# A change to a kernel

A Trainium2 kernel in raw Bass. Each change is traced through the code before it is run; then its result is given, and at the end why.

## The inputs

From the reference program:

~~~python
D_MODEL = 1024
BATCH = 1
SEQ = 128
DEPTH = 2
DEC_BATCH = 1
DEC_SEQ = 256
PAST_LEN = 128
GRID_W = 64
N_BRANCH = 3
D_A = D_MODEL // 2
N_A = 64
H_A = D_A // N_A
W_LORA = 64
A_LORA = 64
G_LORA = 128
D_B = D_MODEL // 2
DH_B = 64
H_B = D_B // DH_B
NA_KH = 8
NA_KW = 16
D_C = D_MODEL // 2
DH_C = 64
H_C = D_C // DH_C
RET_CHUNK = 64
D_FF = 2816
ROPE_BASE = 10000.0
QBLOCK = 128
RWKV_COLS = 3 * D_A + W_LORA + A_LORA + G_LORA
NA_COLS = 3 * D_B
RET_COLS = 4 * D_C
GATE_COLS = N_BRANCH * D_MODEL
IN_COLS = RWKV_COLS + NA_COLS + RET_COLS + GATE_COLS
NEG_BIG = -1e9
RWKV_LN_EPS = 64e-5
RET_GN_EPS = 1e-5
F32 = jnp.float32
kernel_name = 'hybrid_rwkv7_natten_retention_diffusion_step'
~~~

The reference program's inputs, by name, type and shape:

~~~text
x_prompt: float32 [1, 128, 1024]
x_sample: float32 [1, 256, 1024]
cache_na_k: float32 [1, 2, 8, 128, 64]
cache_na_v: float32 [1, 2, 8, 128, 64]
state_rwkv: float32 [1, 2, 2, 8, 64, 64]
state_ret: float32 [1, 2, 2, 8, 64, 64]
c: float32 [1, 1024]
c_ctx: float32 [1024]
ada_w: float32 [2, 1024, 6144]
ada_b: float32 [2, 6144]
norm_mix_pre: float32 [2, 1024]
norm_mix_post: float32 [2, 1024]
norm_ffn_pre: float32 [2, 1024]
norm_ffn_post: float32 [2, 1024]
w_in: float32 [2, 1024, 8448]
rwkv_conv: float32 [2, 3, 1792]
rwkv_w0: float32 [2, 2, 512]
rwkv_w_up: float32 [2, 2, 64, 512]
rwkv_a0: float32 [2, 2, 512]
rwkv_a_up: float32 [2, 2, 64, 512]
rwkv_g_up: float32 [2, 128, 512]
rwkv_k_k: float32 [2, 512]
rwkv_k_a: float32 [2, 512]
rwkv_r_k: float32 [2, 8, 64]
rwkv_ln_g: float32 [2, 512]
rwkv_ln_b: float32 [2, 512]
na_rpb: float32 [2, 8, 15, 31]
ret_decay: float32 [2, 2, 8]
ret_gn: float32 [2, 512]
w_o_rwkv: float32 [2, 512, 1024]
w_o_na: float32 [2, 512, 1024]
w_o_ret: float32 [2, 512, 1024]
w_out: float32 [2, 1024, 1024]
ffn_up: float32 [2, 1024, 5632]
ffn_conv: float32 [2, 3, 5632]
ffn_down: float32 [2, 2816, 1024]
~~~

## The kernel

This version passes the check below. Parts that the changes do not touch are left out, as marked.

~~~python
from contextlib import ExitStack
import concourse.bass as bass
from concourse import mybir
F32 = mybir.dt.float32
F32R = mybir.dt.float32r
U32 = mybir.dt.uint32
ALU = mybir.AluOpType
ACT = mybir.ActivationFunctionType
AX = mybir.AxisListType
P = 128
D = 1024
KT = D // P
DEPTH = 2
SEQ, DEC = 128, 256
GAP = SEQ
LAT = SEQ + 2
TP = LAT + DEC
TT = [0, LAT, LAT + P]
CH = 64
PAIRS = 4
FT = 22
DECAY_C = 0.6065306597126334
RING = 5
LEVELS = 6
STREAMS = [(0, 1, 0, SEQ), (1, 2, LAT, TP)]
# ... lines 26 to 28 left out
PAIR_BLOCKS = 10 + 8
# ... lines 30 to 33 left out
BLOCKS = DOWN0 + FT
PRM = {}
NPRM = 0
# ... lines 37 to 41 left out
PK = {}
NPK = 0
# ... lines 44 to 47 left out
CN = {}
NCN = 0
# ... lines 50 to 54 left out
PER = {
# ... lines 56 to 71 left out
    def __init__(self, handle):
        self.h = handle
        self.n = 0
    def by(self, ins, k=1):
        ins.then_inc(self.h, k)
        self.n += k
        return self.n
class Lane:
    def __init__(self, eng, step, z_free):
        self.eng, self.step, self.z_free = eng, step, z_free
    def do(self, ins, sig=None, free=None):
        if free is not None:
            ins.then_inc(self.z_free[free % 2], 1)
            self.last = self.z_free[free % 2], free // 2 + 1
        else:
            sig = sig or self.step
            self.last = sig.h, sig.by(ins)
    def settle(self):
        self.eng.wait_ge(*self.last)
def trunk(nc, xin, wstream, prm_d, pk_d, cc_d, const_d, x_out, nak, nav, srw, srt):
    ctx = ExitStack()
    with ctx:
        def sb(name, cols, dt=F32):
            return ctx.enter_context(nc.sbuf_tensor(name, [P, cols], dt))
        const = sb("const", NCN)
        xres = sb("xres", KT * TP)
# ... lines 98 to 104 left out
        rstd = sb("rstd", TP + 6)[:, 0:TP]
        WORK = 6 * 1024 + 2 * (KT + FT) * TP + 200
        work_at = nc.sbuf_base
        work = sb("work", WORK)
        part = nc.alloc_sbuf_tensor_at("part", [P, WORK], F32R, offset=work_at)
        psz = ctx.enter_context(nc.psum_tensor("psz", [P, 2, 512], F32))
        psw = ctx.enter_context(nc.psum_tensor("psw", [P, 6, 512], F32))
        def cv(name, n, a=0):
            return const[:, CN[name] + a:CN[name] + a + n]
# ... lines 114 to 120 left out
        def par(name, i):
            return prm[:, PRM[name] + i:PRM[name] + i + 1]
        taken = [0]
        def sm(n):
            taken[0] += n
            assert taken[0] <= 384
            return small[:, taken[0] - n:taken[0]]
        mod = sm(96).rearrange("p (m s) -> p m s", s=2)
        scale1 = sm(16).rearrange("p (m s) -> p m s", s=2)
        scale2 = sm(16).rearrange("p (m s) -> p m s", s=2)
        gate1 = sm(16).rearrange("p (m s) -> p m s", s=2)
        gate2 = sm(16).rearrange("p (m s) -> p m s", s=2)
# ... lines 133 to 148 left out
        def wk(n):
            at[0] += n
            assert at[0] <= WORK, at[0]
            return work[:, at[0] - n:at[0]]
# ... lines 153 to 202 left out
        def parts(first, n):
            t = [part[:, first + i * TP:first + (i + 1) * TP] for i in range(2 * n)]
            return list(zip(t[:n], t[n:]))
        hsp = parts(6 * 1024, KT)
        ybuf = [work[:, 6 * 1024 + i * TP:6 * 1024 + (i + 1) * TP] for i in range(KT)]
# ... lines 208 to 216 left out
        gate = [ctmp[0:3], ctmp[3:6]]
# ... lines 218 to 221 left out
        def sem(name):
            s = ctx.enter_context(nc.semaphore(name))
            handles.append(s)
            return Signal(s)
        setup = ctx.enter_context(nc.semaphore("setup"))
# ... lines 227 to 242 left out
        S = {n: sem(n) for n in names}
        z_free = [sem("z_free0").h, sem("z_free1").h]
        with nc.Block() as block:
            @block.sync
            def _(sp):
                sp.dma_start(const[:, :], const_d).then_inc(setup, 16)
                sp.dma_start(xres[:, :], xin).then_inc(setup, 16)
                sp.dma_start(cc[:, :], cc_d).then_inc(setup, 16)
                sp.wait_ge(setup, 48 + 5)
            @block.vector
            def _(dve):
                dve.memset(hbuf[:, :], 0.0).then_inc(setup, 1)
                dve.memset(mix[:, :], 0.0).then_inc(setup, 1)
                dve.memset(eps_rms, 1e-6).then_inc(setup, 1)
                dve.memset(eps_rw, 64e-5).then_inc(setup, 1)
                dve.memset(eps_rt, 1e-5).then_inc(setup, 1)
        with nc.Fori(0, DEPTH) as layer:
            with nc.Block() as block:
                ZPP = 20
                ZP, ZM = 2, 2 + ZPP * PAIRS
                ZO = ZM + 6 * KT
                ZU = ZO + KT
                ZD = ZU + 2 * FT
                MT = [("gate", 0, 0, 0, 0), ("gate", 0, 1, 1, 0), ("out", 0, 0, 2, 0), ("out", 0, 1, 2, 1),
                      ("gate", 0, 2, 3, 0), ("gate", 1, 0, 4, 0), ("out", 0, 2, 5, 0), ("out", 1, 0, 5, 1),
                      ("gate", 1, 1, 6, 0), ("gate", 1, 2, 7, 0), ("out", 1, 1, 8, 0), ("out", 1, 2, 8, 1)]
                def read_up(j):
                    if j < OUT0 - MERGE0:
                        last = max(i for i in range(12) if MT[i][3] == j % 9)
                        return S["z_done"].h, ZM + 12 * (j // 9) + last + 1
                    if j < DOWN0 - MERGE0:
                        return S["z_done"].h, ZO + j - (OUT0 - MERGE0) + 1
                    un = 8 * (j - (DOWN0 - MERGE0)) + 7
                    if un % FT == FT - 1:
                        return S["z_done"].h, ZD + un // FT + 1
                    return S["half_used"].h, sum(u % FT != FT - 1 for u in range(7, un + 1, 8))
                def at_of(name, p, i):
                    return S[name].h, PER[name] * p + i + 1
                def tok(t, c):
                    return slice(TT[t] + CH * c, TT[t] + CH * c + CH)
                def hc(c):
                    return slice(CH * c, CH * c + CH)
                def order_of(d):
                    return (1, 2, 0) if d == 0 else (2, 1, 0)
                def chunk_of(s, n, d):
                    j = n if d == 0 else (1 if s else 3) - n
                    return (0 if s else 1 + j // 2), j % 2
                def g_bank(lv, hb):
                    return (2 + hb, hb)[(lv + 1) % 2]
                def x_bank(lv, hb):
                    return (2 + hb, hb)[lv % 2]
                def z(zi, n=TP):
                    return psz[:, zi % 2, 0:n]
                def w(b, a=0, n=TP):
                    return psw[:, b, a:a + n]
                def rows(hb):
                    return slice(64 * hb, 64 * hb + 64)
                JOBS = [(hb, kind) for hb in range(2) for kind in range(3)]
                @block.sync
                def _(sp):
                    sp.dma_start(prm[:, :], prm_d[layer]).then_inc(S["prm_in"].h, 16)
                    for b in range(RING):
                        sp.dma_start(ring[:, b * 1024:(b + 1) * 1024], wstream[layer, b]).then_inc(w_loaded[b].h, 16)
                    with sp.Fori(1, MERGE0 // RING + 1) as i:
                        for b in range(RING):
                            sp.wait_ge(S["w_used"].h, i * RING + (b - RING + 1))
                            sp.dma_start(ring[:, b * 1024:(b + 1) * 1024], wstream[layer, i * RING + b]).then_inc(w_loaded[b].h, 16)
                    with sp.Fori(MERGE0 // RING + 1, BLOCKS // RING) as i:
                        for b in range(RING):
                            sp.wait_ge(S["w_lo"].h, i * RING + (b - RING + 1 - MERGE0))
                            sp.dma_start(ring[:, b * 1024:(b + 1) * 1024], wstream[layer, i * RING + b]).then_inc(w_loaded[b].h, 16)
                @block.tensor
                def _(pe):
                    used = [0]
                    def mm(out, a, b, start=True, stop=True, sig=None):
                        ins = nc.tensor.matmul(out, a, b, start=start, stop=stop, skip_group_check=True)
                        if sig:
                            S[sig].by(ins)
                        elif used[0]:
                            S["w_used"].by(ins, used[0])
                            used[0] = 0
                    def tr(out, a, sig=None):
                        ins = nc.tensor.transpose(out, a, ident)
                        if sig:
                            S[sig].by(ins)
                    def loaded(b):
                        pe.wait_ge(w_loaded[b % RING].h, 16 * (b // RING + 1))
                        return slot[b % RING]
                    def opened(zi):
                        if zi >= 2:
                            pe.wait_ge(z_free[zi % 2], zi // 2)
                        return z(zi)
                    def dense(zi, b, src=h):
                        out, wt = opened(zi), loaded(b)
                        for k in range(KT):
                            mm(out, wt[:, k, :], src[k], k == 0, k == KT - 1, "z_done" if k == KT - 1 else None)
                        used[0] += 1
                    def freed(zi):
                        pe.wait_ge(z_free[zi % 2], zi // 2 + 1)
                    def flipped(zi, src):
                        opened(zi)
                        for i, a in enumerate(src):
                            tr(psz[:, zi % 2, i * P:(i + 1) * P], a, "z_done" if i == 2 else None)
                    def turned(zi, zs, src):
                        pe.wait_ge(z_free[zs % 2], zs // 2 + 1)
                        opened(zi)
                        for t in range(3):
                            tr(psz[:, zi % 2, t * P:(t + 1) * P], src[:, TT[t]:TT[t] + P], "z_done" if t == 2 else None)
                    def sum_squares(j):
                        for k in range(KT):
                            pe.wait_ge(S["sq_ready"].h, KT * j + k + 1)
                            mm(w(0), ones, sq[k % 2], k == 0, k == KT - 1, "ss_done" if k == KT - 1 else "sq_used")
                    def mod_turned(q, src):
                        for c in range(4):
                            tr(w(1 + q, c * P, P), src[:, c * P:c * P + P], "ada_done" if c == 3 else None)
                    def ada_late(p, i):
                        j, k = 2 * (p % 2) + i % 2, i // 2
                        b = PAIR0 + PAIR_BLOCKS * p + 10 + k
                        if i == 0:
                            opened(ZP + ZPP * p + 19)
                        if i % 2 == 0:
                            loaded(b)
                        mm(psz[32 * j:32 * j + 2, (ZP + ZPP * p + 19) % 2, :], cs[:, k, :], ring2[b % RING][:, i % 2, :],
                           k == 0, k == KT - 1, "z_done" if i == 2 * KT - 1 else None)
                        used[0] += i % 2
# ... lines 368 to 387 left out
                        def ada_steps(n):
                            for _ in range(n):
                                ada_late(p, late[0])
                                late[0] += 1
# ... lines 392 to 422 left out
                        def attend(i):
                            if i >= 2:
                                values_mm(i - 2)
                            if i < 6:
                                scores_mm(i)
# ... lines 428 to 593 left out
                        def state(s, n, d, hb):
                            if s:
                                return nst[rows(hb), 4, d, :]
                            if n:
                                return st[rows(hb), n - 1, 0, d, :]
                            a = PK["s_rw"] + 64 * d
                            return pk[rows(hb), a:a + 64]
# ... lines 601 to 652 left out
                    def three(out, j, c, src, first, last, sig):
                        hi, lo = src
                        a, b = whi[j % 3][:, c * P:(c + 1) * P], wlo[j % 3][:, c * P:(c + 1) * P]
                        mm(out, a, hi, first, False)
                        mm(out, a, lo, False, False)
                        mm(out, b, hi, False, last, sig)
                    def dense_split(zi, j, src, wait=None):
                        out = opened(zi)
                        pe.wait_ge(S["w_lo"].h, j + 1)
                        for k in range(KT):
                            if wait:
                                pe.wait_ge(S[wait[0]].h, wait[1] + k + 1)
                            three(out, j, k, src[k], k == 0, k == KT - 1, "z_done" if k == KT - 1 else None)
                    for mp in range(KT // 2):
                        for i, (kind, m, b, blk_, half) in enumerate(MT):
                            zi, j = ZM + 12 * mp + i, 9 * mp + blk_
                            if mp == 0 and i == 2:
# ... lines 670 to 674 left out
                                for q in (1, 2):
                                    mod_turned(q, modr2[:, 512 * (q - 1):512 * q])
                            if kind == "gate":
                                dense_split(zi, j, hsp, ("h_lo", 0) if mp == i == 0 else None)
                                continue
# ... lines 680 to 686 left out
                    for m in range(KT):
                        dense_split(ZO + m, OUT0 - MERGE0 + m, gsp, None if m else ("g_lo", 0))
                        if m:
                            pe.wait_ge(S["sq_ready"].h, KT + m)
# ... lines 691 to 696 left out
                    for m in range(KT):
                        out = opened(ZD + m)
                        for k in range(FT):
                            un = FT * m + k
# ... lines 701 to 707 left out
                        if m:
                            pe.wait_ge(S["sq_ready"].h, 3 * KT + m)
                            mm(w(0), ones, sq[(m - 1) % 2], m == 1, False, "sq_used")
                    pe.wait_ge(S["sq_ready"].h, 4 * KT)
                    mm(w(0), ones, sq[(KT - 1) % 2], False, True, "ss_done")
                @block.scalar
                def _(act):
                    L = Lane(act, S["a_step"], z_free)
                    def run(out, src, f=ACT.Copy, sig=None, free=None, **kw):
                        L.do(nc.scalar.activation(out, src, f, **kw), S[sig] if sig else None, free)
                    def seen(zi):
                        act.wait_ge(S["z_done"].h, zi + 1)
                    def square_out(src, k, j):
                        if k >= 2:
                            act.wait_ge(S["sq_used"].h, (KT - 1) * j + k - 1)
                        elif j:
                            act.wait_ge(S["ss_done"].h, j)
                        run(sq[k % 2], src, ACT.Square, "sq_ready")
                    def root(j):
                        act.wait_ge(S["ss_done"].h, j + 1)
                        run(rstd, w(0), ACT.Sqrt, "rt_root", scale=1.0 / D, bias=eps_rms)
                    def modulate(j, scale, shift, parts=False):
                        for k in range(KT):
                            act.wait_ge(S["hnorm"].h, KT * j + k + 1)
                            for s, _, a, b in STREAMS:
                                run(h[k][:, a:b], h[k][:, a:b], ACT.Identity, "h_ready",
                                    scale=scale[:, k, s:s + 1], bias=mod[:, shift + k, s:s + 1])
                            if parts:
                                L.settle()
                                run(hsp[k][0], h[k], sig="h_hi")
                    run(cs, cc[:, :].rearrange("p (k s) -> p k s", s=2), ACT.Silu, "silu_c")
                    for k in range(KT):
                        square_out(x[k], k, 0)
                    root(0)
                    def mod_rows():
                        for j in range(4):
                            act.wait_ge(S["row_done"].h, j + 1)
                            r = slice(32 * j, 32 * j + 2)
                            run(modr[r, :], psw[r, 1, :], sig="row_ready")
                    def late_rows(p, zi):
                        seen(zi)
                        for i in range(2):
                            j, q = 2 * (p % 2) + i, p // 2
                            r = slice(32 * j, 32 * j + 2)
                            run(modr2[r, 512 * q:512 * q + 512], psz[r, zi % 2, :], sig=None if i else "row_ready",
                                free=zi if i else None)
                    act.wait_ge(S["prm_in"].h, 16)
                    run(lt, prm[:, PRM["dec_ch"]:PRM["dec_ch"] + 24], ACT.Abs)
                    L.settle()
                    run(lt, lt, ACT.Exp, "lp_exp", scale=-1.0)
                    act.wait_ge(S["rows_clear"].h, 2)
                    mod_rows()
                    act.wait_ge(S["mod_ready"].h, 1)
                    modulate(0, scale1, 0)
                    def centre_tap(dst, zi, name, tile):
                        seen(zi)
                        run(dst, z(zi), ACT.Identity, "c_ready", scale=par(name, 3 * tile + 1), bias=0.0)
                    centre_tap(lwal, 0, "conv", 12)
                    centre_tap(lgl, 1, "conv", 13)
# ... lines 767 to 770 left out
                    def load_pack(p):
                        act.dma_start(pk[:, :], pk_d[layer, p]).then_inc(S["pk_in"].h, 16)
                    load_pack(0)
                    for p in range(PAIRS):
# ... lines 775 to 780 left out
                        seen(zb + 3)
                        run(nq, z(zb + 3), free=zb + 3, scale=0.125)
                        if p:
                            act.wait_ge(*at_of("o_ready", p - 1, 0))
# ... lines 785 to 787 left out
                        for d in range(2):
                            act.wait_ge(*at_of("lw_done", p, d))
                            run(sg[d], w(2 + d), ACT.Sigmoid, "sig_ready", bias=par("w0", 4 * d + p))
                        for d in range(2):
                            act.wait_ge(*at_of("la_done", p, d))
                            run(aa[d], w(4 + d), ACT.Sigmoid, "sig_ready", bias=par("a0", 4 * d + p))
                        seen(zb + 4)
                        run(gr, z(zb + 4), free=zb + 4)
# ... lines 796 to 801 left out
                        def decays(d):
                            act.wait_ge(*at_of("scan_ready", p, d))
                            if d:
                                act.wait_ge(*at_of("til_ready", p, 0))
                                act.wait_ge(*at_of("rr_ready", p, 0))
                            run(Pi, Ls, ACT.Exp, "exp_ready", scale=DECAY_C)
                            run(Pc, Ls, ACT.Exp, "exp_ready", scale=-DECAY_C)
                            act.wait_ge(*at_of("lx_ready", p, d))
                            run(Px, Lx, ACT.Exp, "exp_ready", scale=-DECAY_C)
                        def attend(i):
                            if i >= 2:
# ... lines 813 to 884 left out
                        def six(a):
                            return a.rearrange("p (x c) -> p x c", x=6)
# ... lines 887 to 889 left out
                        for lv in range(1, LEVELS):
# ... lines 891 to 899 left out
                            elif lv in (2, 3):
# ... lines 901 to 905 left out
                                if lv == 3:
# ... lines 907 to 909 left out
                                    for d in range(2):
                                        for hb in range(2):
                                            i = 8 + 8 * d + 2 * p + hb
                                            run(zeta[:, 2 * d + hb:2 * d + hb + 1], cv("zp", 1, d), ACT.Exp,
                                                scale=lg[:, i:i + 1])
                            else:
                                retain(lv - 4)
# ... lines 917 to 940 left out
                        act.wait_ge(*at_of("gn_done", p, 1))
                        run(yroot, w(3), ACT.Sqrt, "yroot_ready", scale=1.0 / 64, bias=eps_rw)
                        if p + 1 < PAIRS:
                            load_pack(p + 1)
                    def split(j):
                        if j >= BLOCKS - MERGE0:
                            return
                        b = MERGE0 + j
                        act.wait_ge(w_loaded[b % RING].h, 16 * (b // RING + 1))
                        if j >= 3:
                            act.wait_ge(*read_up(j - 3))
                        run(whi[j % 3], ring[:, b % RING * 1024:(b % RING + 1) * 1024], sig="w_hi")
# ... lines 953 to 964 left out
                    def merged_hi(m):
                        act.wait_ge(S["mrg_ready"].h, m + 1)
                        run(gsp[m][0], mraw[m % 2], sig="g_hi")
                    act.wait_ge(S["m_lo"].h, 3 * PAIRS)
                    for mp in range(KT // 2):
                        for i, (kind, m, b, blk_, half) in enumerate(MT):
                            zi, mm_ = ZM + 12 * mp + i, 2 * mp + m
                            if kind == "gate":
                                seen(zi)
                                if mm_ >= 2:
                                    act.wait_ge(S["mrg_ready"].h, mm_ - 1)
                                run(gate[m][b], z(zi), ACT.Sigmoid, free=zi)
                            if i == 11 or MT[i + 1][3] != blk_:
                                split(9 * mp + blk_ + 3)
                            if i == 8:
                                merged_hi(2 * mp)
                            if i == 0 and mp:
                                merged_hi(2 * mp - 1)
                    merged_hi(KT - 1)
                    for m in range(KT):
                        seen(ZO + m)
                        square_out(z(ZO + m), m, 1)
                        run(ybuf[m], z(ZO + m), free=ZO + m)
                        split(OUT0 - MERGE0 + m + 3)
                    root(1)
                    for k in range(KT):
                        act.wait_ge(S["x_upd"].h, k + 1)
                        square_out(x[k], k, 2)
                    root(2)
                    modulate(1, scale2, 24, True)
                    for i in range(FT + 2):
                        if i < FT:
                            if i >= 2:
                                act.wait_ge(S["act_raw"].h, i - 1)
                            for v in range(2):
                                centre_tap(ctmp[2 * (i % 2) + v], ZU + 2 * i + v, "fconv", i + FT * v)
                                split(UP0 - MERGE0 + 2 * i + v + 3)
                        if 1 <= i <= FT:
                            zi = ZU + 2 * i - 1
                            act.wait_ge(z_free[zi % 2], zi // 2 + 1)
                            g_ = ctmp[2 * ((i - 1) % 2) + 1]
                            run(g_, g_, ACT.Gelu_apprx_tanh, "gelu_ready")
                        if i >= 2:
                            act.wait_ge(S["act_raw"].h, i - 1)
                            run(asp[i - 2][0], araw[i % 2], sig="act_hi")
                    d0 = DOWN0 - MERGE0
                    for m in range(KT):
                        for un in range(FT * m, FT * m + FT):
                            if un % 8 == 7 and un % FT != FT - 1:
                                split(d0 + un // 8 + 3)
                        seen(ZD + m)
                        square_out(z(ZD + m), m, 3)
                        run(ybuf[m], z(ZD + m), free=ZD + m)
                        if (FT * m + FT) % 8 == 0:
                            split(d0 + FT * (m + 1) // 8 - 1 + 3)
                    root(3)
                @block.vector
                def _(dve):
                    L = Lane(dve, S["v_step"], z_free)
                    V = nc.vector
                    def sig_of(sig, free):
                        return S[sig] if sig else None, free
                    def tt(out, a, b, op=ALU.mult, sig=None, free=None):
                        L.do(V.tensor_tensor(out, a, b, op), *sig_of(sig, free))
                    def ts(out, a, s1, s2=None, op0=ALU.mult, op1=ALU.bypass, sig=None):
                        L.do(V.tensor_scalar(out, a, s1, s2, op0, op1), *sig_of(sig, None))
                    def stt(out, a, s_, b, op0=ALU.mult, op1=ALU.mult, sig=None, free=None):
                        L.do(V.scalar_tensor_tensor(out, a, s_, b, op0, op1), *sig_of(sig, free))
                    def recip(out, a, sig=None):
                        L.do(V.reciprocal(out, a), *sig_of(sig, None))
                    def pred(out, mask, data, sig):
                        L.do(V.copy_predicated(out, mask, data), S[sig])
                    def normed(j):
                        for k in range(KT):
                            for s, _, a, b in STREAMS:
                                tt(h[k][:, a:b], x[k][:, a:b], rstd[:, a:b], sig="hnorm" if s else None)
                    def rstd_of(j):
                        dve.wait_ge(S["rt_root"].h, j + 1)
                        recip(rstd, rstd)
                        L.settle()
                    def residual(j, gate):
                        for k in range(KT):
                            tt(ybuf[k], ybuf[k], rstd)
                            L.settle()
                            for s, _, a, b in STREAMS:
                                stt(x[k][:, a:b], ybuf[k][:, a:b], gate[:, k, s:s + 1], x[k][:, a:b], op1=ALU.add,
                                    sig="x_upd" if s else None)
                    def taps(dst, zi, name, tile):
                        taps.n += 1
                        dve.wait_ge(S["c_ready"].h, taps.n)
                        zt = z(zi)
                        stt(dst[:, 1:TP], zt[:, 0:TP - 1], par(name, 3 * tile), dst[:, 1:TP], op1=ALU.add)
                        L.settle()
                        stt(dst[:, 0:TP - 1], zt[:, 1:TP], par(name, 3 * tile + 2), dst[:, 0:TP - 1], op1=ALU.add, free=zi)
                    taps.n = 0
                    dve.wait_ge(S["prm_in"].h, 16)
                    dec = prm[:, PRM["dec_ch"]:PRM["dec_ch"] + 24]
                    ts(omka, prm[:, PRM["k_a"]:PRM["k_a"] + 4], -1.0, 1.0, op1=ALU.add)
                    ts(lg, dec, 0.0, op0=ALU.min)
                    dve.wait_ge(S["lp_exp"].h, 1)
                    ts(ls, lt, 2.0, op0=ALU.add)
                    L.settle()
                    recip(ls, ls)
                    L.settle()
                    tt(ls, ls, lt)
                    L.settle()
                    tt(lt, ls, ls)
                    L.settle()
                    ts(lq, lt, 1.0 / 17)
                    for i in range(7, 0, -1):
                        L.settle()
                        stt(lq, lq, 1.0 / (2 * i + 1), lt, op0=ALU.add)
                    L.settle()
                    stt(lq, lq, 1.0, ls, op0=ALU.add)
                    L.settle()
                    stt(lg, lq, -2.0, lg, op1=ALU.add)
                    rstd_of(0)
                    normed(0)
                    def both(name):
                        return prm[:, PRM[name]:PRM[name] + KT].unsqueeze(2).to_broadcast([P, KT, 2])
                    def mod_of(q):
                        dve.wait_ge(S["ada_done"].h, q + 1)
                        for j in range(4):
                            m = 16 * q + 4 * j
                            tt(mod[:, m:m + 4], psw[:, 1 + q, :].rearrange("p (c r) -> p c r", c=4)[:, :, 32 * j:32 * j + 2],
                               prm[:, PRM["ada_b"] + m:PRM["ada_b"] + m + 4].unsqueeze(2).to_broadcast([P, 4, 2]), ALU.add)
                        L.settle()
                    mod_of(0)
                    stt(scale1, mod[:, 8:16], 1.0, both("mix_pre"), op0=ALU.add, sig="mod_ready")
                    taps(lwal, 0, "conv", 12)
                    taps(lgl, 1, "conv", 13)
                    def level_mask(lv, side):
                        m = cv("lev", 128, 128 * lv).bitcast(U32).rearrange("p (d c) -> p d c", d=2)
                        if side:
                            m = m[:, ::-1, :]
                        return m.unsqueeze(2).to_broadcast([P, 2, 3, CH])
                    def by_dir(a):
                        return a.rearrange("p (d t) c -> p d t c", d=2)
                    def by_dir_of(b):
                        return w(b, 0, 384).rearrange("p (d t c) -> p d t c", d=2, t=3)
                    for p in range(PAIRS):
# ... lines 1106 to 1109 left out
                        ts(kk, kc_, par("k_k", p))
                        stt(kd, rc, par("r_k", p), kc_, sig="kk_rk")
                        L.settle()
                        tt(tb, kk, kk, sig="kk_sq")
# ... lines 1114 to 1121 left out
                        for d in range(2):
# ... lines 1123 to 1125 left out
                            order = slice(None, None, -1) if d else slice(None)
                            L.do(V.tensor_tensor_scan(Ls[:, order], rst[:, order], sg[d][:, order], 0.0, ALU.mult, ALU.add),
                                 S["scan_ready"])
                            dve.wait_ge(S["sig_ready"].h, 4 * p + d + 3)
# ... lines 1130 to 1134 left out
                            dve.wait_ge(S["exp_ready"].h, 6 * p + 3 * d + 3)
                            stt(ar[:, d, 0, :], kk, -1.0, Px)
                            tt(bk[:, d, 1, :], kd, Pi)
                            tt(bk[:, d, 0, :], tb, Pi, sig="til_ready")
# ... lines 1139 to 1161 left out
                        def retain(i):
# ... lines 1163 to 1180 left out
                            elif i == 4:
                                dve.wait_ge(*at_of("rgn_done", p, 0))
                                stt(tk, w(4), -1.0 / 64, tq, op1=ALU.add, sig="ryc_ready")
                            elif i == 5:
                                dve.wait_ge(*at_of("rroot_ready", p, 0))
# ... lines 1186 to 1188 left out
                                L.settle()
                                stt(mixed[2][p], tk, par("gn", p), tg, sig="ro_ready")
                        for i in range(4):
                            attend(i)
                        for q in range(3):
                            for hb in range(2):
                                dve.wait_ge(*at_of("am_done", p, 2 * q + hb))
                                m = cv("tri", 256).rearrange("p (d c) -> p d c", d=2)[:, (2 * q) // 3:(2 * q + 1) // 3 + 1]
                                m = m.unsqueeze(2).to_broadcast([P, m.shape[1], 2, P])
                                if q != 1:
                                    m = m.to_broadcast([P, 2, 2, P])
                                tt(au[:, hb, 2 * q:2 * q + 2],
                                   w((2 * q + hb) % 4, 0, 512).rearrange("p (x k c) -> p x k c", x=2, k=2), m, sig="au_ready")
# ... lines 1202 to 1208 left out
                        for lv in range(1, LEVELS):
# ... lines 1210 to 1219 left out
                            if lv == 2:
                                for hb in range(2):
                                    i = 8 + 2 * p + hb
                                    ts(dtab[:, hb, :], cv("posd", 384), lg[:, i:i + 1])
                                    L.settle()
                                    stt(dtab[:, hb, :], cv("negd", 384), lg[:, i + 8:i + 9], dtab[:, hb, :], op1=ALU.add,
                                        sig="dt_ready")
                        retain(2)
                        dve.wait_ge(*at_of("dg_ready", p, 0))
                        for c in range(2):
                            dve.wait_ge(*at_of("mi_done", p, c))
                            tt(by_dir(mi[:, c]), by_dir_of(c), dg[:, :, c::2, :], ALU.add, sig="mi_ready")
                        dve.wait_ge(*at_of("nn_ready", p, 3))
                        for n in range(3):
                            dve.wait_ge(*at_of("ch_done", p, n))
                            if n == 1:
                                if p:
                                    dve.wait_ge(S["out_st"].h, 32 * p)
                                tt(st[:, 1], w(3, 0, 256).rearrange("p (s d v) -> p s d v", s=2, d=2), nst[:, 1::4], ALU.add,
                                   sig="ch_ready")
                            else:
                                tt(st[:, n, 0], w(2, 0, 128).rearrange("p (d v) -> p d v", d=2), nst[:, n], ALU.add, sig="ch_ready")
                            if n == 2:
                                continue
                            c = n
                            dve.wait_ge(*at_of("qh_done", p, c))
                            tt(qh[:, c, 0], w(c, 0, 128).rearrange("p (d e) -> p d e", d=2), ar[:, :, 1, tok(0, c)], ALU.add,
                               sig="qh_ready")
                            lat = ar[:, :, 1, LAT:TP].rearrange("p d (t c e) -> p d t c e", t=2, c=2)[:, :, :, c, :]
                            tt(qh[:, c, 1:3], w(c, 128, 256).rearrange("p (t d e) -> p t d e", t=2, d=2),
                               lat.rearrange("p d t e -> p t d e"), ALU.add, sig="qh_ready")
                        retain(4)
                        dve.wait_ge(*at_of("gn_done", p, 0))
                        stt(yc, w(2), -1.0 / 64, yb, op1=ALU.add, sig="yc_ready")
                        retain(5)
                        dve.wait_ge(*at_of("yroot_ready", p, 0))
                        recip(yroot, yroot)
                        L.settle()
                        tt(yc, yc, yroot)
                        L.settle()
                        ts(yc, yc, par("ln_g", p), par("ln_b", p), op1=ALU.add)
                        L.settle()
                        tt(yc, yc, bonus, ALU.add)
                        L.settle()
                        tt(mixed[0][p], yc, gr, sig="o_ready")
                    def lo_of(parts, raw, sig, hi_sig, n):
                        dve.wait_ge(S[hi_sig].h, n)
                        tt(parts[1], raw, parts[0].bitcast(F32), ALU.subtract, sig=sig)
                    for k in range(KT):
                        lo_of(hsp[k], h[k], "h_lo", "h_hi", k + 1)
                    for b in range(3):
                        for k in range(PAIRS):
                            lo_of(msp[b][k], mixed[b][k], "m_lo", "m_hi", PAIRS * b + k + 1)
                    mod_of(1)
                    tt(gate1, mod[:, 16:24], both("mix_post"))
                    mod_of(2)
                    stt(scale2, mod[:, 32:40], 1.0, both("ffn_pre"), op0=ALU.add)
                    tt(gate2, mod[:, 40:48], both("ffn_post"))
                    zg = {}
                    L.settle()
                    for mp in range(KT // 2):
                        for i, (kind, m, b, blk_, half) in enumerate(MT):
                            zi, mm_ = ZM + 12 * mp + i, 2 * mp + m
                            if kind == "gate":
                                zg[m, b] = zi
                                continue
                            dve.wait_ge(z_free[zg[m, b] % 2], zg[m, b] // 2 + 1)
                            dve.wait_ge(S["z_done"].h, zi + 1)
                            if b == 0:
                                tt(mraw[m], z(zi), gate[m][0], free=zi)
                                if mm_:
                                    lo_of(gsp[mm_ - 1], mraw[1 - m], "g_lo", "g_hi", mm_)
                                continue
                            tt(mprod[b - 1], z(zi), gate[m][b], free=zi)
                            L.settle()
                            tt(mraw[m], mraw[m], mprod[b - 1], ALU.add, sig="mrg_ready" if b == 2 else None)
                    lo_of(gsp[KT - 1], mraw[1], "g_lo", "g_hi", KT)
                    rstd_of(1)
                    residual(0, gate1)
                    rstd_of(2)
                    normed(1)
                    for k in range(KT):
                        lo_of(hsp[k], h[k], "h_lo", "h_hi", KT + k + 1)
                    for i in range(FT + 2):
                        if i < FT:
                            for v in range(2):
                                taps(ctmp[2 * (i % 2) + v], ZU + 2 * i + v, "fconv", i + FT * v)
                        if i >= 2:
                            lo_of(asp[i - 2], araw[i % 2], "act_lo", "act_hi", i - 1)
                            L.settle()
                        if 1 <= i <= FT:
                            dve.wait_ge(S["gelu_ready"].h, i)
                            c = 2 * ((i - 1) % 2)
                            tt(araw[(i - 1) % 2], ctmp[c], ctmp[c + 1], sig="act_raw")
                    rstd_of(3)
                    residual(1, gate2)
                @block.gpsimd
                def _(pool):
                    L = Lane(pool, S["p_step"], z_free)
                    G = nc.gpsimd
                    def tt(out, a, b, op=ALU.mult, sig=None):
                        L.do(G.tensor_tensor(out, a, b, op), S[sig] if sig else None)
                    L.do(G.memset(modr, 0.0), S["rows_clear"])
                    L.do(G.memset(modr2, 0.0), S["rows_clear"])
                    pool.wait_ge(S["hnorm"].h, KT)
                    L.do(G.memset(s0.rearrange("p d v -> p (d v)"), 0.0), S["zr_ready"])
                    for p in range(PAIRS):
                        zb = ZP + ZPP * p
                        pool.wait_ge(S["pk_in"].h, 16 * (p + 1))
                        bias = pk[:, PK["bias"]:PK["bias"] + 768].rearrange("p (n c) -> p n c", n=12)
                        tt(bias, bias, cv("colmask", 64).unsqueeze(1).to_broadcast([P, 12, 64]), ALU.add, sig="bias_ready")
                        for d in range(2):
                            pool.wait_ge(S["sig_ready"].h, 4 * p + d + 3)
                            pool.wait_ge(S["bon_done"].h, p + 1)
                            if d:
                                pool.wait_ge(S["til_ready"].h, 2 * p + 1)
                            L.do(G.tensor_scalar(kd, aa[d], par("k_a", p), omka[:, p:p + 1], ALU.mult, ALU.add), S["kd_ready"])
                            pool.wait_ge(S["scan_ready"].h, 2 * p + d + 1)
                            tt(Lx, Ls, sg[d], ALU.subtract, sig="lx_ready")
                            pool.wait_ge(S["exp_ready"].h, 6 * p + 3 * d + 2)
                            e = 0 if d else CH - 1
                            L.do(G.tensor_copy(pend[:, d, 0:2], Pc[:, e:SEQ:CH]))
                            L.do(G.tensor_copy(pend[:, d, 2:6], Pc[:, LAT + e:TP:CH]), S["pend_ready"])
                            tt(ar[:, d, 1, :], rc, Pc, sig="rr_ready")
                        pool.wait_ge(*at_of("til_ready", p, 1))
                        eye = cv("eye", CH)
                        L.settle()
                        L.do(G.tensor_copy(xv.rearrange("p h x c -> p (h x) c"), eye.unsqueeze(1).to_broadcast([P, 12, CH])), S["x_init"])
                        L.do(G.tensor_copy(tvv.rearrange("p h x c -> p (h x) c"), eye.unsqueeze(1).to_broadcast([P, 12, CH])), S["x_init"])
                        pool.wait_ge(*at_of("pend_ready", p, 1))
                        for d in range(2):
                            for n, a, b in ((2, 0, 0), (4, LAT, SEQ)):
                                tt(bkp[:, d, :, b:b + n * CH].rearrange("p k (g e) -> p k g e", g=n),
                                   bk[:, d, :, a:a + n * CH].rearrange("p k (g e) -> p k g e", g=n),
                                   pend[:, d, b // CH:b // CH + n].unsqueeze(1).unsqueeze(3).to_broadcast([P, 2, n, CH]),
                                   sig="bkp_ready" if b else None)
                        tt(dg.rearrange("p d g e -> p (d g) e"), eye.unsqueeze(1).to_broadcast([P, 12, CH]),
                           pend.rearrange("p d g -> p (d g)").unsqueeze(2).to_broadcast([P, 12, CH]), sig="dg_ready")
                        for d in range(2):
                            pool.wait_ge(S["xi_ready"].h, 2 * p + d + 1)
                            pool.wait_ge(S["rope_ready"].h, 2 * (p + 1))
                            tt(qx[:, d, :], tq[:, LAT:TP], xi[:, d, :], sig="qx_ready")
                    for j in range(BLOCKS - MERGE0):
                        pool.wait_ge(S["w_hi"].h, j + 1)
                        raw = ring[:, (MERGE0 + j) % RING * 1024:((MERGE0 + j) % RING + 1) * 1024]
                        tt(wlo[j % 3], raw, whi[j % 3].bitcast(F32), ALU.subtract, sig="w_lo")
# ... lines 1366 to 1368 left out
        with nc.Block() as block:
            @block.sync
            def _(sp):
                sp.dma_start(x_out, xres[:, :]).then_inc(setup, 16)
                sp.wait_ge(setup, 48 + 5 + 16)
def constants():
    import numpy as np
    c = np.zeros((P, NCN), np.float32)
    def put(name, a):
        a = np.asarray(a, np.float32).reshape(P, -1)
        c[:, CN[name]:CN[name] + a.shape[1]] = a
# ... lines 1380 to 1419 left out
def kernel(**inputs):
# ... lines 1421 to 1425 left out
    def colblocks(w):
        n = w.shape[1] // P
        return w.reshape(8, P, n, P).transpose(2, 1, 0, 3).reshape(n, P, 1024)
    def units(u):
        return u.reshape(-1, 8, P, P).transpose(0, 2, 1, 3).reshape(-1, P, 1024)
    def tiles(w):
        return w.reshape(w.shape[0] // P, P, w.shape[1] // P, P).transpose(2, 0, 1, 3)
    def channels(a):
        return a.reshape(-1, P).T
# ... lines 1435 to 1465 left out
        bias = cat([toep[:, :, 2:8], toep[:, :, 1:7]], 1)
# ... lines 1467 to 1490 left out
    args = [nc.dram_tensor(k, v.shape, F32, kind="ExternalInput").ap() for k, v in ins.items()]
    args += [nc.dram_tensor(k, s, F32, kind="ExternalOutput").ap() for k, s in outs.items()]
# ... lines 1493 to 1503 left out
~~~

## The check

Each version is built for the chip and then run in the instruction-level simulator with its race detector on. The run must end, and the outputs must be finite and agree with the reference within bounds. A version can fail by a data race, a semaphore race, a deadlock, NaN or inf, wrong values, a read of memory that it has not written, or a refusal by the build. The simulator fills memory that was never written with NaN and refuses most reads of bytes that still belong to an earlier tile.

## Change 1, to the kernel above

~~~diff
--- before.py
+++ after.py
@@ -726,6 +726,10 @@
                     def root(j):
                         act.wait_ge(S["ss_done"].h, j + 1)
                         run(rstd, w(0), ACT.Sqrt, "rt_root", scale=1.0 / D, bias=eps_rms)
+                    def gated(m, zi, gate):
+                        for s, _, a, b in STREAMS:
+                            run(ybuf[m][:, a:b], z(zi)[:, a:b], ACT.Identity, free=zi if s else None,
+                                scale=gate[:, m, s:s + 1], bias=0.0)
                     def modulate(j, scale, shift, parts=False):
                         for k in range(KT):
                             act.wait_ge(S["hnorm"].h, KT * j + k + 1)
@@ -984,11 +988,13 @@
                     for m in range(KT):
                         seen(ZO + m)
                         square_out(z(ZO + m), m, 1)
-                        run(ybuf[m], z(ZO + m), free=ZO + m)
+                        if m == 0:
+                            act.wait_ge(S["mod_ready"].h, 2)
+                        gated(m, ZO + m, gate1)
                         split(OUT0 - MERGE0 + m + 3)
                     root(1)
                     for k in range(KT):
-                        act.wait_ge(S["x_upd"].h, k + 1)
+                        act.wait_ge(S["x_upd"].h, k // 2 + 1)
                         square_out(x[k], k, 2)
                     root(2)
                     modulate(1, scale2, 24, True)
@@ -1014,7 +1020,7 @@
                                 split(d0 + un // 8 + 3)
                         seen(ZD + m)
                         square_out(z(ZD + m), m, 3)
-                        run(ybuf[m], z(ZD + m), free=ZD + m)
+                        gated(m, ZD + m, gate2)
                         if (FT * m + FT) % 8 == 0:
                             split(d0 + FT * (m + 1) // 8 - 1 + 3)
                     root(3)
@@ -1042,13 +1048,14 @@
                         dve.wait_ge(S["rt_root"].h, j + 1)
                         recip(rstd, rstd)
                         L.settle()
-                    def residual(j, gate):
-                        for k in range(KT):
-                            tt(ybuf[k], ybuf[k], rstd)
+                    def residual():
+                        r2 = rstd.unsqueeze(1).to_broadcast([P, 2, TP])
+                        for k in range(0, KT, 2):
+                            y2 = work[:, 6 * 1024 + k * TP:6 * 1024 + (k + 2) * TP].rearrange("p (k t) -> p k t", k=2)
+                            x2 = xres[:, k * TP:(k + 2) * TP].rearrange("p (k t) -> p k t", k=2)
+                            tt(y2, y2, r2)
                             L.settle()
-                            for s, _, a, b in STREAMS:
-                                stt(x[k][:, a:b], ybuf[k][:, a:b], gate[:, k, s:s + 1], x[k][:, a:b], op1=ALU.add,
-                                    sig="x_upd" if s else None)
+                            tt(x2, x2, y2, ALU.add, sig="x_upd")
                     def taps(dst, zi, name, tile):
                         taps.n += 1
                         dve.wait_ge(S["c_ready"].h, taps.n)
@@ -1274,7 +1281,7 @@
                     tt(gate1, mod[:, 16:24], both("mix_post"))
                     mod_of(2)
                     stt(scale2, mod[:, 32:40], 1.0, both("ffn_pre"), op0=ALU.add)
-                    tt(gate2, mod[:, 40:48], both("ffn_post"))
+                    tt(gate2, mod[:, 40:48], both("ffn_post"), sig="mod_ready")
                     zg = {}
                     L.settle()
                     for mp in range(KT // 2):
@@ -1295,7 +1302,7 @@
                             tt(mraw[m], mraw[m], mprod[b - 1], ALU.add, sig="mrg_ready" if b == 2 else None)
                     lo_of(gsp[KT - 1], mraw[1], "g_lo", "g_hi", KT)
                     rstd_of(1)
-                    residual(0, gate1)
+                    residual()
                     rstd_of(2)
                     normed(1)
                     for k in range(KT):
@@ -1312,7 +1319,7 @@
                             c = 2 * ((i - 1) % 2)
                             tt(araw[(i - 1) % 2], ctmp[c], ctmp[c + 1], sig="act_raw")
                     rstd_of(3)
-                    residual(1, gate2)
+                    residual()
                 @block.gpsimd
                 def _(pool):
                     L = Lane(pool, S["p_step"], z_free)
~~~

### Trace

1. Hunks in order.
 - H1 adds `gated` on the scalar engine: two Identity activations per tile, columns 0:128 and 130:386, from `z(zi)` to `ybuf[m]`, scaled by `gate[:, m, s:s+1]`. The first steps `a_step`, the second steps `z_free`.
 - H2 replaces the full-width copy at ZO, adds a wait for `mod_ready` 2 at m = 0, and changes the `x_upd` wait to `k // 2 + 1`.
 - H3 replaces the copy at ZD with `gated(..., gate2)`.
 - H4 makes `residual` work on pairs of tiles, full width 2 x 386, with one `x_upd` per pair.
 - H5 gives the write of `gate2` the signal `mod_ready`.
 - H6 and H7 change the two calls.

2. Bank release. Does `gated` step `z_free` exactly once per zi? STREAMS gives s = 0, then s = 1, and `free=zi if s else None` passes `free` only on the second. `Lane.do` then increments `z_free[zi % 2]` by 1 and records `zi // 2 + 1`, as the single copy did. The s = 0 activation reads the same bank under `a_step`. The scalar queue is strict FIFO (the Trainium skill, PSUM page), but the page promises nothing explicit about completion from that. A second chain is worth finding. For m + 2, PE passes `sq_ready` KT + m + 1 after its m + 1 matmuls; `square_out` for m + 1 is issued after `gated(m)` on that queue, which is again queue order. So the order of two completions on one engine is what the argument rests on. The skill describes each element going through one pipeline at one per cycle and the engine as having no reorder. The unchanged `late_rows` likewise puts `free` only on its second activation. The second activation starts behind the first on a FIFO engine and is the longer one (256 columns against 128), so its last read is later.

3. Do the readers of `ybuf` see both halves? DVE reads after `rstd_of(1)`, that is `rt_root` 2. `root(1)` is on the scalar queue after all sixteen activations, and it waits for `ss_done` 2, which needs all eight `sq_ready`. The last two writes (m = 7) come before `root(1)` on the FIFO queue, with a PE round trip in between. The old copy relied on the same edge; the new halves have the same position and are shorter.

4. Gate values. Is `gate1` finished when `mod_ready` reaches 2? DVE order: `tt(gate1, ...)` steps `v_step`; `mod_of(2)` ends in `L.settle()`, a wait on the cumulative `v_step` that includes gate1; then scale2, then gate2 with `mod_ready`. So gate1 is complete before gate2 issues. The increment from 0 to 1 came from scale1 in the same layer, and later settles in `v_step` order precede gate2, so the wait for 1 and the wait for 2 each have one increment that meets them. ZD reads `gate2` after the same wait.

5. H5 also changes the settle after gate2: `self.last` is now `mod_ready`, 2, so the count of scale2 on `v_step` is no longer waited for there. Who reads scale2? `modulate(1, scale2, 24, True)`, after `hnorm` KT + 1. Before `normed(1)`, DVE passes `L.settle()` in `residual`, on a `v_step` total that contains scale2. Closed by `tt(y2, y2, r2)` and its settle.

6. Deadlock. ACT waits for `mod_ready` 2 at ZO. DVE issues gate2 before the merge loop, and its needs (`ada_done` 2 and 3) come from PE before merging is far along. The merged tiles that ZO needs are produced by DVE after gate2, so the increment is already past when `seen(ZO)` returns.

7. `x_upd` counts. `residual()` runs k = 0, 2, 4, 6 and signals 1, 2, 3, 4. ACT waits: k = 0 and 1 for 1, k = 2 and 3 for 2, middle k = 5 for 3, last k = 7 for 4. Each covers the pair holding x[k]. The second residual brings 5 to 8 with no printed waiter; the final DMA is in a later Block. No printed line waits for the old 8 or 16.

8. The gap. `gated` leaves columns 128 and 129 of `ybuf` unwritten, yet `y2` and `x2` cover them. The old copy wrote all 386. Who wrote those bytes? `ybuf[i]` starts at 6*1024 + i*TP, the same place as `hsp[i][0]` in the alias `part`. The tensor is another name, but `work_at` makes the bytes the same. For the first residual, hsp's high part is the moving operand of the gate matmuls into `z(zi)` with 386 columns, so it spans the gap; `lo_of(hsp[k], h[k], ...)` also shows its source to be h. The writing line for this half is left out. For the second, `run(hsp[k][0], h[k], sig="h_hi")` writes the full width.

9. What value is in the gap? `hbuf` is zeroed in setup; `normed` and `modulate` write h only within STREAMS. So h at 128 and 129 stays 0, and its high part is 0. Is anything placed over it in between? Printed ctmp, gate, mraw and gsp are live together with hsp in the merge loop, and ctmp is live with hsp in the up phase, so ctmp cannot share those bytes. gsp is live while `ybuf` is being written, and asp likewise at ZD. The gap remains 0 until the residual.

10. Is 0 times rstd finite? Rstd in the gap is the reciprocal of sqrt(sum/D + 1e-6). The old multiply and reciprocal covered the same columns with the same rstd. With finite sums the root is at least 0.001, so the factor is at most 1000 and the product is 0. Then x's gap receives + 0, so it keeps its loaded value, and xres is loaded in full by DMA.

11. Order on these bytes: PE's last read of hsp precedes the z_done that ACT sees before ZO, and before ZD; DVE's read comes after `rt_root`. ACT's next write to `hsp[k][0]` waits for `hnorm` KT + k + 1, issued by DVE after the whole residual and `rt_root` 3. That chain contains x_upd 4.

12. Pair operands. y2 covers 6*1024 + k*TP for 772 columns, exactly ybuf[k] and ybuf[k+1]; k = 6 ends at 6144 + 8*386, within hsp's high half. x2 ends at KT*TP for k = 6. `r2` is a step-0 broadcast of a read operand, the form `cv(...).unsqueeze(1).to_broadcast` already takes. All are in SBUF from partition 0, so no quadrant differs. `L.settle()` separates the write of y2 from its read in x2.

13. Rstd reuse: `root(2)` overwrites rstd after `ss_done` 3, which needs the squares of x[7], hence `x_upd` 4, issued after the last `tt(y2, y2, r2)` had settled. DVE's `normed(1)` reads x after `rt_root` 3, which also follows `x_upd` 4.

14. Operands and arithmetic: Identity with a [P, 1] scale and `bias=0.0` is the form of `centre_tap`; source PSUM, destination SBUF, fp32. The result gate*z*rstd + x is the old product in another order, and the squares still read raw z before gating.

15. Weighing. No fault follows from the printed lines. The riskiest access is `tt(y2, y2, r2)` over the two gap columns that `gated` never writes; it is closed by the full-width `run(hsp[k][0], h[k], ...)` over an h whose gap is memset to 0. The remaining doubt lies in the unprinted first-half write and buffer placement. The forecast is a pass.

Verdict before the run: it passes the check (chance of passing: 88 in 100).

### Result

The version read memory that it had not written, or went out of bounds.

~~~text
RuntimeError: Attempt to read data for sbuf tensor work (id: 16) accessed memory that's potentially conflicting with
  - part_49 (line 109, 
~~~

## Trying a fix

The message, cut after "line 109,", refuses a read through `work` of bytes belonging to `part_49`; line 109 allocates the alias `part`. `STREAMS` spans 0:128 and 130:386, so `gated` leaves columns 128 and 129 of each `ybuf[m]` unwritten. Those bytes were last written through `part`, as `hsp[m][0]`. Change 1's `tt(y2, y2, r2)` reads all 386 columns, where the old full-width copy had first retaken the gap for `work`. Steps 8 and 9 found the gap but judged only its value, zero, not its ownership. As long as `residual` reads all 386 columns, the gap must be written through `work` before `residual`. Running the first activation up to `LAT` does so for ZO and ZD with no added instruction and keeps the paired residual. `x2` lies in unaliased `xres`.

~~~diff
--- before.py
+++ after.py
@@ -729,5 +729,6 @@
                     def gated(m, zi, gate):
                         for s, _, a, b in STREAMS:
-                            run(ybuf[m][:, a:b], z(zi)[:, a:b], ACT.Identity, free=zi if s else None,
+                            e = b if s else LAT
+                            run(ybuf[m][:, a:e], z(zi)[:, a:e], ACT.Identity, free=zi if s else None,
                                 scale=gate[:, m, s:s + 1], bias=0.0)
                     def modulate(j, scale, shift, parts=False):
~~~

The two activations now cover 0:130 and 130:386, so every byte of `y2` is written through `work` before `residual`. Signal counts stay the same. The new effect is that x's gap may receive a nonzero sum; `normed` and `modulate` skip those columns, and the column-wise `ones` sums keep them apart. The old code already multiplied the full-width z by rstd. Remaining risk: a non-finite gap, output handling in left-out lines, or a fault hidden so far. Chance of passing: 86 in 100.

The patched version passed the check.

The run confirms that writing columns 128 and 129 through `work` removes the refusal; the patched version was not run on a chip. The patch makes both uses of `gated` write the gap through `work` before it is read and adds no wait, but x's gap may now change. That the first half's gap came through `hsp[m][0]` rests on a left-out line. "judged only its value" is false of step 8: it named the ownership, "The tensor is another name", and dismissed it.

## Why change 1 failed

The rule comes from the check's statement: most reads of bytes that still belong to an earlier tile are refused, whatever value they hold. Before the change, `run(ybuf[m], z(ZO + m), free=ZO + m)` and its counterpart at ZD protected the read by writing the full width under `work`.

On a chip (not run) the gap likely holds the zero of `hbuf` in the failing version, since h is written only inside STREAMS; the product is 0 and the gap of x is unchanged. The code thus points to an objection of the checker only.

The trace in hindsight. Step 8 found the exact place and passed over it. It asked who wrote the gap of `ybuf`, answered with `hsp` through `part`, and dismissed the difference with "but `work_at` makes the bytes the same." That is the condition the check refuses. Steps 9 and 10 then argued only about the value, which cannot close a question of ownership, and step 15 repeated that closure. The line `part = nc.alloc_sbuf_tensor_at(...)` beside `for s, _, a, b in STREAMS` in `gated`, with STREAMS ending at SEQ = 128 and restarting at LAT = 130, showed it before the run.

Step 2's result stands, since no run blamed that place, the patched version keeps the two activations with `free` on the second, and `late_rows` already has the form; only its reason, completion order from a FIFO queue and a longer second activation, is thin. Its second chain is false: `sq_ready` KT + m + 1 is the signal of `square_out` for m, which is issued before `gated(m)`, so that wait says nothing about the reads in `gated(m)`, and the release rests on the `z_free` step of the second activation alone. Step 3's "with a PE round trip in between" fails in the same way: `ss_done` 2 needs the `sq_ready` of `square_out` for m = 7, which is issued before `gated` for m = 7, so the round trip does not start from the last two writes of `ybuf`. `rt_root` 2 follows those writes only by the order of the scalar queue, as it followed the old copy, so the result of step 3 stands. Step 5 is right that the settle in `residual` covers scale2; the one in `rstd_of(1)` already does so earlier.

To carry over. When a full-width write into a tensor that aliases another is narrowed to slices, check that every later read is narrowed too, or that the columns left out were last written under the tensor that is read, because columns last written through the other tensor belong to it for the checker even where their value is a harmless zero.
